# A change to a kernel

A Trainium2 kernel in raw Bass. Each change is traced through the code before it is run; then its result is given, and at the end why.

## The inputs

From the reference program:

~~~python
D_MODEL = 1024
BATCH = 1
SEQ = 256
DEPTH = 2
DEC_BATCH = 1
DEC_SEQ = 64
PAST_LEN = 256
CHUNK = 64
Q_BLOCK = 128
EPS = 1e-6
NEG_INF = -1e30
H_A = 4
DK_A = 32
DV_A = 64
GLA_RANK = 16
GLA_TAU = 16.0
H_D = 4
DK_D = 64
DV_D = 128
H_R = 4
DK_R = 64
DV_R = 64
ROPE_BASE = 10000.0
D_FF = 2816
W_GLA = H_A * DV_A
W_DIFF = H_D * DV_D
W_RET = H_R * DV_R
D_MIX = W_GLA + W_DIFF + W_RET
IN_SPLITS = (GLA_RANK, H_A * DK_A, H_A * DK_A, W_GLA, W_GLA,
             2 * H_D * DK_D, 2 * H_D * DK_D, W_DIFF,
             H_R * DK_R, H_R * DK_R, W_RET, W_RET)
D_IN = 3344
kernel_name = 'hymba_gla_diff_retention_macaron_step'
_drawn_inputs = setup_inputs
def setup_inputs(seed: int = 0) -> dict:
    key = jax.random.key(seed)
    ks = jax.random.split(key, 24)
    f32 = jnp.float32
    def nrm(k, shape, scale):
        return jax.random.normal(k, shape, f32) * scale
    def gain(k, shape):
        return 1.0 + 0.05 * jax.random.normal(k, shape, f32)
    return {
        'x_prompt': nrm(ks[0], (BATCH, SEQ, D_MODEL), 1.0),
        'x_sample': nrm(ks[1], (DEC_BATCH, DEC_SEQ, D_MODEL), 1.0),
        'cache_diff_k': nrm(ks[2], (DEPTH, DEC_BATCH, PAST_LEN, H_D, 2 * DK_D), 1.0),
        'cache_diff_v': nrm(ks[3], (DEPTH, DEC_BATCH, PAST_LEN, H_D, DV_D), 1.0),
        'state_gla': nrm(ks[4], (DEPTH, DEC_BATCH, H_A, DK_A, DV_A), 1.0),
        'state_ret': nrm(ks[5], (DEPTH, DEC_BATCH, H_R, DK_R, DV_R), 1.0),
        'ffn1_norm_pre': gain(ks[6], (DEPTH, D_MODEL)),
        'ffn1_w_up': nrm(ks[7], (DEPTH, D_MODEL, 2 * D_FF), D_MODEL ** -0.5),
        'ffn1_w_down': nrm(ks[8], (DEPTH, D_FF, D_MODEL), D_FF ** -0.5),
        'ffn1_norm_post': gain(ks[9], (DEPTH, D_MODEL)),
        'mix_norm_pre': gain(ks[10], (DEPTH, D_MODEL)),
        'w_in': nrm(ks[11], (DEPTH, D_MODEL, D_IN), D_MODEL ** -0.5),
        'w_gla_a2': nrm(ks[12], (DEPTH, GLA_RANK, H_A * DK_A), GLA_RANK ** -0.5),
        'b_gla_a': nrm(ks[13], (DEPTH, H_A * DK_A), 0.1),
        'gla_norm': gain(ks[14], (DEPTH, H_A, DV_A)),
        'diff_lambda': nrm(ks[15], (DEPTH, 4, DK_D), 0.1),
        'diff_subln': gain(ks[16], (DEPTH, DV_D)),
        'ret_norm': gain(ks[17], (DEPTH, H_R, DV_R)),
        'w_out': nrm(ks[18], (DEPTH, D_MIX, D_MODEL), D_MIX ** -0.5),
        'mix_norm_post': gain(ks[19], (DEPTH, D_MODEL)),
        'ffn2_norm_pre': gain(ks[20], (DEPTH, D_MODEL)),
        'ffn2_w_up': nrm(ks[21], (DEPTH, D_MODEL, 2 * D_FF), D_MODEL ** -0.5),
        'ffn2_w_down': nrm(ks[22], (DEPTH, D_FF, D_MODEL), D_FF ** -0.5),
        'ffn2_norm_post': gain(ks[23], (DEPTH, D_MODEL)),
    }
def setup_inputs(seed=0):
    import zlib
    import numpy as np
    out = dict(_drawn_inputs(seed))
    spreads = {}
    factors = {'diff_lambda': 3.473}
    for name, (base, spread) in spreads.items():
        noise = np.random.default_rng([zlib.crc32(name.encode()), seed]).standard_normal(out[name].shape)
        drawn = base * np.exp(spread * noise) if base else spread * noise
        out[name] = jnp.asarray(drawn.astype(out[name].dtype))
    for name, factor in factors.items():
        out[name] = (out[name] * factor).astype(out[name].dtype)
    return out
~~~

## The kernel

This version passes the check below. Parts that the changes do not touch are left out, as marked.

~~~python
from contextlib import ExitStack
import numpy as np
import concourse.bass as bass
from concourse import mybir
F32 = mybir.dt.float32
F32R = mybir.dt.float32r
U8 = mybir.dt.uint8
ACT = mybir.ActivationFunctionType
ALU = mybir.AluOpType
AX = mybir.AxisListType
P = 128
DEPTH, D, D_FF, D_IN = 2, 1024, 2816, 3344
T_P, T_S, PAST = 256, 64, 256
T = T_P + T_S
KD = D // P
KF = D_FF // P
TOK = (0, 128, 192)
EPS = 1e-6
RANK, H, DK_A, DV_A, DK_D, DV_D, DK_R, DV_R = 16, 4, 32, 64, 64, 128, 64, 64
C_BIAS, C_GLA, C_ATT, C_RET, C_LAM, C_ATT1, C_MAPS = 0, 1, 3, 4, 6, 7, 8
PARAMS = 6 * KD + 9
ROW_B = 6 * 2 * KD
ROW_GLA, ROW_ATT, ROW_RET = ROW_B + 2, ROW_B + 6, ROW_B + 8
ROWS = ROW_B + 12
AHEAD_OUT = {3: (6,), 4: (7,), 5: (8, 9), 6: (10,)}
THIRD = ((0, 8), (8, 15), (15, 22))
N_UP, N_DOWN, N_MIX, N_OUT = 2 * KF, 3 * KD, 27, KD
U_F1, U_MIX = 0, N_UP + N_DOWN
U_OUT = U_MIX + N_MIX
U_F2 = U_OUT + N_OUT
UNITS = U_F2 + N_UP + N_DOWN
SLOTS = 6
X_IN_BANK = (4, 5, 7)
X_BANK, Y_BANK = (0, 1, 4, 5, 7, 6), (0, 1, 4, 5, 7, 2)
G_F1, G_MIX = 0, KF + KD
G_OUT = G_MIX + N_MIX
G_F2 = G_OUT + N_OUT
GROUPS = G_F2 + KF + KD
GK, GQ, GV, RQ, RK, RV, GR, RG = 0, 1, 2, 4, 6, 8, 22, 24
DQ, DKK, DV = (10, 13, 16, 19), (11, 14, 17, 20), (12, 15, 18, 21)
NZ = 22
PLACE = [sum(j not in DQ for j in range(i)) for i in range(26)]
W_IN_TILE = (1, 0, 2, 3, 18, 19, 20, 21, 22, 23, 6, 10, 14, 7, 11, 15, 8, 12, 16, 9, 13, 17, 4, 5, 24, 25)
ROW_AT = {0: (0, 0, 2), 1: (0, 2, 2), 2: (0, 4, 1), 6: (64, 0, 2), 7: (64, 2, 2), 3: (64, 4, 1)}
SQUARE_PAIRS = ((0, 6), (1, 7), (2, 3))
HEAD_ROWS = 5
HEAD_ORDER = (2, 3, 0, 1, 4, 6, 5, 7)
LATE_HI = (2, 3)
SPREAD_BANK = (3, 5, 4, 5, 4, 5, 4, 5)
STAT_OF = {"b": 4, "c": 5}
STAT_BANK = {"b": 4, "c": 6}
LEVELS = (128, 64, 32, 16, 8, 4, 2, 1, 0)
SPLITS = DKK + DV + (GV, GV + 1, RV, RV + 1)
ATT = [(h, b) for h in range(H) for b in range(3)]
KEYS = (1, 2, 3)
BIAS_AT = (0, 128, 384)
OPENING = 4
WARM = (512, 512, 256)
PIECES = 8
G_BANK = tuple(v if v < OPENING + 2 else (v - OPENING - 2) % 3 for v in range(N_MIX))
G_PRIOR = tuple(max([w for w in range(v) if G_BANK[w] == G_BANK[v]], default=None) for v in range(N_MIX))
def tile_steps(v, *cuts):
    at = (0,) + cuts + (KD,)
    return [("part", v, a, b) for a, b in zip(at, at[1:])]
P8 = {v: tile_steps(v, 4) for v in range(OPENING, N_MIX)}
SCHEDULE = (
# ... lines 67 to 166 left out
MILESTONES = milestones()
READER = {"tok": ("act", "tok"), "ret_kt": ("act", "ret_kt"), "ketok": ("act", "ketok"), "ret_s": ("dve", "ret_s"),
          "ret_o": ("dve", "ret_o"), "ret_mu": ("dve", "ret_xc"), "stat": ("act", "sqrt_")}
SHARED = [(kind, "" if not arg else arg[0]) for kind, *arg in SCHEDULE
          if kind in READER and (kind, *arg) not in (("stat", "b"), ("stat", "c"))]
def constants():
    parts, at = [], {}
    def add(name, a):
        at[name] = (sum(x.shape[1] for x in parts), a.shape[1])
        parts.append(a.astype(np.float32))
# ... lines 177 to 181 left out
    add("lam", np.tile(np.concatenate([lam, 1.0 - lam])[None, :], (P, 1)))
# ... lines 183 to 201 left out
    def bias(qp, kp):
        return np.where(kp[None, :] // 64 <= qp[:, None] // 64, -np.abs(qp[:, None] - kp[None, :]), -1e30)
# ... lines 204 to 223 left out
def build(nc, ins, outs, table_at):
    ctx = ExitStack()
    with ctx:
        def sb(name, shape, dt=F32):
            return ctx.enter_context(nc.sbuf_tensor(name, shape, dt))
        def sem(name):
            return ctx.enter_context(nc.semaphore(name))
# ... lines 231 to 236 left out
        NCONST = sum(n for _, n in table_at.values())
        FIRST = table_at["cos"][0]
        N_PAR = 16 * 9
# ... lines 240 to 246 left out
        gains = [par[:, l, 0:6 * KD].rearrange("p (a k) -> p a k", a=6) for l in range(DEPTH)]
# ... lines 248 to 256 left out
        def placer(start):
            here = [start]
            def place(name, shape, dt=F32):
                size = (1 if dt == U8 else 4) * int(np.prod(shape[1:]))
                t = nc.alloc_sbuf_tensor_at(name, shape, dt, offset=here[0])
                here[0] += (size + 31) // 32 * 32
                return t
            return place, here
        place, here = placer(base)
        xn_h = place("xn_h", [P, KD, T], F32R)
# ... lines 267 to 291 left out
        gv_tok = place("gv_tok", [P, 3, 256])
        gk_tok = place("gk_tok", [P, 3, P])
# ... lines 294 to 325 left out
        ps = ctx.enter_context(nc.psum_tensor("ps", [P, 8, 512], F32))
# ... lines 327 to 329 left out
        def half(i, hf):
            return i, slice(hf * 512, hf * 512 + 512)
        def slot(l, u):
            return (l * UNITS + u) % SLOTS
        def C(name):
            a, n = table_at[name]
            return const[:, a:a + n]
# ... lines 337 to 351 left out
        evac = sem("evac")
        x_new = sem("x_new")
        y_norm = sem("y_norm")
        xn_hi, xn_lo = sem("xn_hi"), sem("xn_lo")
# ... lines 356 to 380 left out
        def mark(who, instruction, name):
            reached[who] = reached[who] % len(MILESTONES[who]) + 1
            assert place_of[who][name] == reached[who], (who, name, MILESTONES[who][reached[who] - 1])
            instruction.then_inc(mix[who], 1)
        def after(e, l, who, name):
            e.wait_ge(mix[who], l * len(MILESTONES[who]) + place_of[who][name])
        def then_pass(e):
            e.sem_inc(passed, 1)
        block = ctx.enter_context(nc.Block())
        rearr = lambda t: t[:, :, :].rearrange("p a b -> p (a b)")
        def low_rank(t, c):
            return t[:, :].rearrange("p (k c) -> p k c", c=P)[:, :, c:c + RANK]
        @block.sync
        def _(sp):
            def load(l, u, s, src, k):
                sp.wait_ge(w_used, l * UNITS + u + 1)
                sp.dma_start(raw[s][:, 0:k * P].rearrange("p (k c) -> p k c", k=k), src).then_inc(raw_in[s], 16)
            def columns(w, l, c, r0=0, r1=D):
                return w[l, r0:r1, c].rearrange("(k p) c -> p k c", p=P)
            def up_pair(l, u0, w_up, q, i):
                for g in range(2):
                    u = 2 * q + g
                    load(l, 6 * i + (u0 + u), slot(l, u0 + u), columns(w_up, l, bass.ds(3 * P * i + (g * D_FF + q * P), P)), KD)
            def ffn(l, u0, w_up, w_down, i0=0):
                with sp.Fori(i0, KF // 3) as i:
                    for q in range(3):
                        up_pair(l, u0, w_up, q, i)
                up_pair(l, u0, w_up, 0, KF // 3)
                with sp.Fori(0, KD // 2) as i:
                    for b in range(2):
                        for t, (a, z_) in enumerate(THIRD):
                            u = u0 + N_UP + 3 * b + t
                            load(l, 6 * i + u, slot(l, u), columns(w_down, l, bass.ds(2 * P * i + b * P, P), a * P, z_ * P), z_ - a)
# ... lines 414 to 464 left out
        def landed(l, u):
            return 16 * ((l * UNITS + u) // SLOTS + 1)
        def blocks_of(u):
            if U_F1 + N_UP <= u < U_MIX or U_F2 + N_UP <= u < UNITS:
                a, z_ = THIRD[(u - (U_F1 if u < U_MIX else U_F2) - N_UP) % 3]
                return z_ - a
            return KD
        def hi(act, l, u, i=0):
            if u >= UNITS:
                l, u = l + 1, u - UNITS
            if l < DEPTH:
                s, cols = slot(l, u), blocks_of(u) * P
                act.wait_ge(raw_in[s], 16 * i + landed(l, u))
                if u == U_MIX:
                    act.activation(low_rank(w_h[s], 0), low_rank(raw[s], 0), ACT.Copy).then_inc(w_hi, 1)
                else:
                    act.activation(w_h[s][:, 0:cols], raw[s][:, 0:cols], ACT.Copy).then_inc(w_hi, 1)
        def lo(dve, l, u, i=0):
            if u >= UNITS:
                l, u = l + 1, u - UNITS
            if l < DEPTH:
                s, cols = slot(l, u), blocks_of(u) * P
                dve.wait_ge(w_hi, 6 * i + (l * UNITS + u + 1))
                if u == U_MIX:
                    dve.tensor_tensor(low_rank(w_h[s], 32), low_rank(raw[s], 0), low_rank(w_h[s], 0), ALU.subtract).then_inc(w_lo, 1)
                else:
                    dve.tensor_tensor(w_l[s][:, 0:cols], raw[s][:, 0:cols], w_h[s][:, 0:cols], ALU.subtract).then_inc(w_lo, 1)
        @block.gpsimd
        def _(pool):
            def add_y(l, m):
                for k in range(1, KD):
                    pool.wait_ge(y_norm, (l * 3 + m) * KD + k + 1)
                    pool.tensor_tensor(x[:, k, :], x[:, k, :], y[:, k, :], ALU.add).then_inc(x_new, 1)
            def first_sum_x():
                for k in range(1, KD - 2):
                    pool.wait_ge(sq_x, k + 1)
                    if k > 1:
                        pool.wait_ge(x_add, k - 1)
                    i = pool.tensor_tensor(ssum_x[:, :], y[:, 0, :] if k == 1 else ssum_x[:, :], y[:, k, :], ALU.add)
                    i.then_inc(x_add if k < KD - 3 else x_sum_hi, 1)
            def sum_x(l, n):
                for k in range(5, KD):
                    pool.wait_ge(sq_x, (l * 3 + n) * KD + k + 1)
                    if k > 5:
                        pool.wait_ge(x_add, (l * 3 + n) * 2 + 2 + k - 5)
                    i = pool.tensor_tensor(ssum_x[:, :], y[:, 4, :] if k == 5 else ssum_x[:, :], y[:, k, :], ALU.add)
                    i.then_inc(x_add if k < KD - 1 else x_sum_hi, 1)
            def dist(l, n):
                c = LEVELS[n]
                cols = slice(0, T_P if c >= 64 else T)
                after(pool, l, "pool", f"qk{n - 2}")
                v = decay[:, cols].rearrange("p (b c) -> p b c", c=2 * c)
                mark("pool", pool.tensor_tensor(wgt[n % 2][:, cols].rearrange("p (b c) -> p b c", c=2 * c), v,
                                                v[:, :, c - 1:c].broadcast_to([P, v.shape[1], 2 * c]), ALU.subtract), f"dist{n}")
            def qk(l, n):
                cols = slice(0, T_P if LEVELS[n] >= 64 else T)
                after(pool, l, "act", f"weight{n}")
                if n >= 2:
                    after(pool, l, "pe", f"level{n - 2}")
                halves = lambda t: t.rearrange("p (b h c) -> p b h c", h=2, c=LEVELS[n])
                for side, tile in ((0, GK), (1, GQ)):
                    i = pool.tensor_tensor(halves(qk_w[n % 2][:, side, cols])[:, :, side, :], halves(z[:, tile, cols])[:, :, side, :],
                                           halves(wgt[n % 2][:, cols])[:, :, side, :], ALU.mult)
                mark("pool", i, f"qk{n}")
            pool.memset(a2[:, :, :], 0.0).then_inc(zeroed, 1)
            pool.memset(pick[:, :, :].bitcast(F32), 0.0).then_inc(zeroed, 1)
            for l in range(DEPTH):
# ... lines 532 to 566 left out
                pool.memset(minus_half[:, :], -0.5)
                pool.memset(gk_tok[:, 2, :], 0.0)
                pool.memset(rk_tok[:, 2, :], 0.0)
                pool.memset(near[:, :, :], 0.0)
# ... lines 571 to 575 left out
                for kind, *arg in SCHEDULE:
                    n = arg[0] if arg else None
                    if kind == "weight":
                        qk(l, n)
                        if n < 6:
                            dist(l, n + 2)
                    elif kind == "tok" and n == 7:
                        after(pool, l, "act", "tok7")
                        then_pass(pool)
                        for t, name in ((dk_tok, "k"), (dv_tok, "v")):
# ... lines 586 to 589 left out
                            pool.dma_start(o[bass.ds(l, 1), 0].rearrange("a p h d -> p (a h d)"),
                                           t[64:128, 2, :, :].rearrange("p h d -> p (h d)")).then_inc(kv_stored, 16)
                    elif kind == "root" and n != "a":
                        after(pool, l, "dve", f"var_{n}")
                        mark("pool", pool.tensor_tensor(inv_h[:, STAT_OF[n] - 4, :], var_h[:, STAT_OF[n] - 4, :], minus_half[:, :], ALU.pow),
                             f"inv_{n}")
                add_y(l, 1)
                sum_x(l, 2)
                after(pool, l, "dve", "states")
                then_pass(pool)
                for i, name in enumerate(("prompt", "sample")):
# ... lines 601 to 613 left out
        def _(pe):
            pe.sem_inc(w_used, SLOTS)
            def product(out, s, blk, xh, xl, first, last):
                w = slice(blk * P, blk * P + P)
                pe.matmul(out, w_h[s][:, w], xl, start=first, stop=False)
                pe.matmul(out, w_l[s][:, w], xh, start=False, stop=False)
                return pe.matmul(out, w_h[s][:, w], xh, start=False, stop=last)
            def tile_part(s, bank, k0, k1, order=range(KD), xh=xn_h, xl=xn_l):
                for i in range(k0, k1):
                    k = order[i]
                    mm = product(ps[:, bank, 0:T], s, k, xh[:, k, :], xl[:, k, :], i == 0, i == KD - 1)
                if k1 == KD:
                    mm.then_inc(w_used, 1)
            def opening_step(l, u0, n, i, order=range(KD), xh=xn_h, xl=xn_l):
                k = order[i]
                out = lambda t: ps[:, t, 0:T]
                block = lambda w, t: w[slot(l, u0 + t)][:, k * P:(k + 1) * P]
                pe.wait_ge(w_hi, l * UNITS + u0 + OPENING)
                pe.wait_ge(xn_hi, (l * 4 + n) * KD + i + 1)
                for t in range(OPENING):
                    pe.matmul(out(t), block(w_h, t), xh[:, k, :], start=i == 0, stop=False)
                pe.wait_ge(w_lo, l * UNITS + u0 + OPENING)
                for t in range(OPENING):
                    if u0 + t != U_MIX:
                        pe.matmul(out(t), block(w_l, t), xh[:, k, :], start=False, stop=False)
                pe.wait_ge(xn_lo, (l * 4 + n) * KD + i + 1)
                for t in range(OPENING):
                    mm = pe.matmul(out(t), block(w_h, t), xl[:, k, :], start=False, stop=i == KD - 1)
                    if i == KD - 1:
                        mm.then_inc(w_used, 1)
            def opening(l, u0, n, m):
                for i in range(KD // 2):
                    opening_step(l, u0, n, i)
                if u0 == U_MIX:
                    low_rank_and_next(l, n)
                for t in range(2 if u0 == U_MIX else 0, OPENING):
                    if t == OPENING - 1:
                        stat_x(l, m)
                    for i in range(KD // 2, KD):
                        if t == 0:
                            pe.wait_ge(xn_lo, (l * 4 + n) * KD + i + 1)
                        tile_part(slot(l, u0 + t), t, i, i + 1)
            def low_rank_and_next(l, n):
                rest = range(KD // 2, KD)
                block = lambda w, t, k: w[slot(l, U_MIX + t)][:, k * P:(k + 1) * P]
                for k in rest:
                    pe.wait_ge(xn_hi, (l * 4 + n) * KD + k + 1)
                    pe.matmul(ps[:, 0, 0:T], block(w_h, 0, k), xn_h[:, k, :], start=False, stop=False)
                    pe.matmul(ps[:, 1, 0:T], block(w_h, 1, k), xn_h[:, k, :], start=False, stop=False)
                    pe.matmul(ps[:, 1, 0:T], block(w_l, 1, k), xn_h[:, k, :], start=False, stop=False)
                for t in range(2):
                    for k in rest:
                        if t == 0:
                            pe.wait_ge(xn_lo, (l * 4 + n) * KD + k + 1)
                        mm = pe.matmul(ps[:, t, 0:T], block(w_h, t, k), xn_l[:, k, :], start=False, stop=k == KD - 1)
                    mm.then_inc(w_used, 1)
            def stat_x(l, m):
                pe.wait_ge(x_sum, l * 3 + m + 1)
                pe.matmul(ps_stat[:, 0:T], C("ones").broadcast_to([P, P]), ssum[:, :], start=True, stop=True).then_inc(x_stat, 1)
            def stat_y(l, m):
                pe.wait_ge(y_acc, (l * 3 + m + 1) * (KD - 1) + 2)
                for i in range(3):
                    pe.matmul(ps_stat[:, i:i + 1], ssum[:, TOK[i]:TOK[i] + P], C("ones")[:, 0:1], start=i == 0, stop=False,
                              skip_group_check=True)
                pe.wait_ge(y_sq, (l * 3 + m + 1) * KD)
                for i in range(3):
                    mm = pe.matmul(ps_stat[:, i:i + 1], sq[1][:, TOK[i]:TOK[i] + P], C("ones")[:, 0:1], start=False, stop=True,
                                   skip_group_check=True)
                mm.then_inc(ss_mm, 1)
            def gla_state(l):
                pe.wait_ge(evac, l * GROUPS + G_OUT + 5)
                after(pe, l, "act", "ketok")
                for i in range(2):
                    pe.matmul(ps[:, 4, 0:256], gk_tok[:, i, :], gv_tok[:, i, :], start=i == 0, stop=i == 1)
                mark("pe", pe.matmul(ps[:, 4, 256:512], gk_tok[:, 2, :], gv_tok[:, 2, :], start=True, stop=True,
                                     skip_group_check=True), "gla_state")
            def ret_state(l):
                pe.wait_ge(evac, l * GROUPS + G_OUT + 6)
                after(pe, l, "act", "ret_kt1")
                after(pe, l, "act", "tok11")
                for j in range(2):
                    c = slice(j * P, (j + 1) * P)
                    for i in range(2):
                        pe.matmul(ps[:, 5, 2 * j * P:(2 * j + 1) * P], rk_tok[:, i, c], rv_tok[:, i, c], start=i == 0, stop=i == 1,
                                  skip_group_check=True)
                    mm = pe.matmul(ps[:, 5, (2 * j + 1) * P:(2 * j + 2) * P], rk_tok[:, 2, c], rv_tok[:, 2, c],
                                   start=True, stop=True, skip_group_check=True)
                mark("pe", mm, "ret_state")
            def spread(l, m):
                if m == 1:
                    gla_state(l)
                else:
                    pe.matmul(ps_rs[:, 0:256], C("ident"), const[:, 0:256], start=True, stop=True)
                pe.wait_ge(inv_out, l * 3 + m + 1)
                for i in range(3):
                    mm = pe.matmul(ps_rs[:, TOK[i]:TOK[i] + P], inv[:, i:i + 1].broadcast_to([P, P]), C("ident"),
                                   start=True, stop=True)
                mm.then_inc(rs_mm, 1)
            def keep_busy(n):
                for _ in range(n):
                    pe.matmul(ps_stat[:, 128:384], C("ident"), const[:, 0:256], start=True, stop=True, skip_group_check=True)
            def ffn(l, u0, g0, norm, n, m):
                def up_pair(i, q, free):
                    pe.wait_ge(w_lo, 6 * i + (l * UNITS + u0 + 2 * q + 2))
                    if free:
                        pe.wait_ge(evac, 3 * i + (l * GROUPS + g0 + q - 2))
                    for g in range(2):
                        tile_part(slot(l, u0 + 2 * q + g), 2 * q + g, 0, KD)
                if l == 0 and norm == 0:
                    first_opening()
                else:
                    opening(l, u0, n, m)
                    if norm == 4:
                        after(pe, l, "act", "state_copies")
                    up_pair(0, 2, False)
                with pe.Fori(1, KF // 3) as i:
                    for q in range(3):
                        up_pair(i, q, True)
                up_pair(KF // 3, 0, True)
                def down_pair(i):
                    for b in range(2):
                        pe.wait_ge(evac, 2 * i + (l * GROUPS + g0 + KF + b - 1))
                        for t, (a, z_) in enumerate(THIRD):
                            u = u0 + N_UP + 3 * b + t
                            pe.wait_ge(w_lo, 6 * i + (l * UNITS + u + 1))
                            pe.wait_ge(hid_lo, (l * 2 + norm // 4) * KF + z_)
                            for k in range(a, z_):
                                mm = product(ps[:, 2 + b, 0:T], slot(l, u), k - a, hid_h[:, k, :], hid_l[:, k, :], k == 0, k == KF - 1)
                            mm.then_inc(w_used, 1)
                with pe.Fori(0, KD // 2 - 1) as i:
                    down_pair(i)
                last = l == DEPTH - 1 and norm == 4
                if last:
                    pe.wait_ge(evac, l * GROUPS + g0 + KF)
                    turned(x, X_BANK, 0, KD, x_turn)
                down_pair(KD // 2 - 1)
                stat_y(l, norm // 2)
                if last:
                    pe.wait_ge(evac, l * GROUPS + g0 + KF + KD - 1)
                    pe.wait_ge(x_turned, 6)
                    turned_rows(0)
                    pe.wait_ge(evac, l * GROUPS + g0 + KF + KD)
                    turned_rows(1)
                else:
                    spread(l, norm // 2)
                    if norm == 0:
                        turn_past_keys(l)
                        keep_busy(2)
                    else:
                        keep_busy(4)
            def turn_past_keys(l):
                pe.wait_ge(past_keys_in, (l + 1) * 16)
                for n in range(2):
                    for h in range(H):
                        mm = pe.transpose(ps_m[:, n, h * P:(h + 1) * P], kc_raw[:, n, h * P:(h + 1) * P], C("ident"))
                    mark("pe", mm, f"kct{n}")
            def turned(t, banks, k0, k1, done):
                for k in range(k0, k1):
                    for i in range(3):
                        mm = pe.transpose(ps[:, banks[2 * i + k // 4], (k % 4) * P:(k % 4) * P + P], t[:, k, TOK[i]:TOK[i] + P],
                                          C("ident"))
                    if k % 4 == 3:
                        mm.then_inc(done, 1)
            def turned_rows(hf):
                for i in (2, 0, 1):
                    for k in range(4 * hf, 4 * hf + 4):
                        mm = pe.transpose(ps[:, Y_BANK[2 * i + hf], (k % 4) * P:(k % 4) * P + P], y[:, k, TOK[i]:TOK[i] + P], C("ident"))
                    mm.then_inc(y_turn, 1)
            def turn_x(k):
                if k % 2 == 0:
                    pe.wait_ge(x_chunk[k // 2], 32)
                if k >= 3:
                    pe.wait_ge(x_new, k - 2)
                for i in (2, 0, 1):
                    mm = pe.transpose(ps[:, X_IN_BANK[k % 3], TOK[i]:TOK[i] + P], x_in[:, i, k * P:(k + 1) * P], C("ident"))
                mm.then_inc(x_mm, 1)
            def first_block(t, k):
                g, q = t % 2, t // 2
                return slice((k % 2 * 4 + g * 2 + q) * P, (k % 2 * 4 + g * 2 + q + 1) * P)
            def first_step(k):
                s = k // 2
                pe.wait_ge(w_hi if k % 2 else first_hi, s + 1)
                pe.wait_ge(xn_hi, k + 1)
                for t in range(OPENING):
                    pe.matmul(ps[:, t, 0:T], w_h[s][:, first_block(t, k)], xn_h[:, k, :], start=k == 0, stop=False)
                pe.wait_ge(w_lo if k % 2 else first_lo, s + 1)
                for t in range(OPENING):
                    pe.matmul(ps[:, t, 0:T], w_l[s][:, first_block(t, k)], xn_h[:, k, :], start=False, stop=False)
                pe.wait_ge(xn_lo, k + 1)
                for t in range(OPENING):
                    mm = pe.matmul(ps[:, t, 0:T], w_h[s][:, first_block(t, k)], xn_l[:, k, :], start=False, stop=k == KD - 1)
                if k % 2:
                    mm.then_inc(w_used, 1)
            def first_opening():
# ... lines 808 to 825 left out
                for t in range(OPENING, OPENING + 2):
                    def part(w, v, k0, k1, first=False, last=False):
                        for k in range(k0, k1):
                            mm = pe.matmul(ps[:, t, 0:T], w[:, k * P:(k + 1) * P], v[:, k, :], start=first and k == 0,
                                           stop=last and k == KD - 1)
                        return mm
                    pe.wait_ge(w_hi, t + 1)
                    part(w_h[t], xn_h, 0, KD, first=True)
                    part(w_h[t], xn_l, 0, KD)
                    pe.wait_ge(w_lo, t + 1)
                    part(w_l[t], xn_h, 0, KD, last=True).then_inc(w_used, 1)
                    if t == OPENING:
                        pe.wait_ge(first_consts, 16)
# ... lines 839 to 841 left out
            def heads_out(bank, j, sc, v_tok, s0, q0):
                pair = (2 * j, 2 * j + 1)
                out = lambda h: ps[half_rows(h), bank, :]
                v = lambda h, i: v_tok[:, i, h * 64:(h + 1) * 64]
                s = lambda h: sc[:, h, :, :].rearrange("p b c -> p (b c)")
                for h in pair:
                    pe.matmul(out(h)[:, 0:256], v(h, 0), s(h)[:, 256:512], start=True, stop=False, skip_group_check=True)
                for h in pair:
                    pe.matmul(out(h)[:, 128:256], v(h, 1), s(h)[:, 0:128], start=False, stop=False, skip_group_check=True)
                for h in pair:
                    pe.matmul(out(h)[:, 256:320], v(h, 2), s(h)[:, 192:256], start=False, stop=False, skip_group_check=True)
                return pe.matmul(ps[:, bank, 256:320], s0[:, j, :], q0, start=False, stop=True, skip_group_check=True)
            def shared_free(l, kind, n=""):
                i = SHARED.index((kind, n))
                if i:
                    who, name = READER[SHARED[i - 1][0]]
                    after(pe, l, who, f"{name}{SHARED[i - 1][1]}")
                else:
                    pe.wait_ge(evac, l * GROUPS + G_MIX + OPENING)
            def mixer_step(l, kind, n):
# ... lines 862 to 903 left out
                elif kind == "gla_o":
                    after(pe, l, "act", "placed")
                    pe.wait_ge(states_in, (l + 1) * 96)
                    mark("pe", heads_out(5 + n, n, scores, gv_tok, s0_a, q_s[:, :]), f"gla_o{n}")
                elif kind == "ret_s":
                    after(pe, l, "dve", "rot3")
                    after(pe, l, "dve", f"ret_s{n - 1}" if n else "score8")
                    shared_free(l, kind, n)
                    q, k = z[:, RQ + n, :], z[:, RK + n, :]
                    for at, w, si, ti, st in ((256, 256, 0, 0, True), (0, 128, P, P, False), (128, 128, TOK[2], TOK[2], False)):
                        for hh, bank in ((0, 3), (1, 7)):
                            r = half_rows(hh)
# ... lines 916 to 953 left out
                elif kind == "att_o":
# ... lines 955 to 962 left out
                    for kt in range(KEYS[b]):
                        v = vc[:, kt, h * P:(h + 1) * P] if b == 2 and kt < 2 else dv_tok[:, kt, h, :]
                        mm = pe.matmul(ps[:, 7, b * P:(b + 1) * P], v, probs_t[:, kt, :], start=b == 0, stop=kt == b, skip_group_check=True)
                    mark("pe", mm, f"att_o{n}")
# ... lines 967 to 1002 left out
            for l in range(DEPTH):
                ffn(l, U_F1, G_F1, 0, 0, 0)
                opening(l, U_MIX, 1, 1)
                pe.wait_ge(tables_loaded, PIECES * 16)
                pe.wait_ge(pick_loaded, 64)
                for kind, *arg in SCHEDULE:
                    if kind == "part":
                        v, k0, k1 = arg
                        if k0 == 0:
                            pe.wait_ge(w_lo, l * UNITS + U_MIX + v + 1)
                            if G_PRIOR[v] is not None:
                                pe.wait_ge(evac, l * GROUPS + G_MIX + G_PRIOR[v] + 1)
                            if G_BANK[v] in (4, 5):
                                after(pe, l, "act", f"kct{G_BANK[v] - 4}")
                        tile_part(slot(l, U_MIX + v), G_BANK[v], k0, k1)
                    else:
                        mixer_step(l, kind, arg[0] if arg else None)
                for v in range(OPENING, N_OUT):
                    pe.wait_ge(w_lo, l * UNITS + U_OUT + v + 1)
                    if v >= 6:
                        pe.wait_ge(evac, l * GROUPS + G_OUT + v - 5)
                    tile_part(slot(l, U_OUT + v), v % 6, 0, KD, HEAD_ORDER, xw_h, xw_l)
                stat_y(l, 1)
                spread(l, 1)
                ret_state(l)
                keep_busy(1)
                ffn(l, U_F2, G_F2, 4, 3, 2)
        @block.scalar
        def _(act):
            act.dma_start(const[:, 0:P], ins["tables"][:, 0:P]).then_inc(ident_loaded, 16)
            act.dma_start(par_in[0:DEPTH * KD, :], ins["ffn1_norm_pre"].rearrange("l (k p) -> (l k) p", p=P)).then_inc(gain_loaded, 16)
            for c in range(KD // 2):
                cols = slice(2 * c * P, 2 * (c + 1) * P)
                act.dma_start(x_in[64:128, 2, cols], ins["x_sample"][0, :, cols]).then_inc(x_chunk[c], 16)
            act.preload_act_table(ACT.Sqrt)
            def tile(t, k):
                return t[:, k, :] if isinstance(k, int) else t[:, bass.ds(k, 1), :].rearrange("p a t -> p (a t)")
            def split_hi(l, n, k, src, gain):
                scale = 1.0 if gain is None else gains[l][:, gain, k:k + 1]
                dst = xw_h if gain is None else xn_h
                act.activation(dst[:, k, :], src[:, k, :], ACT.Copy, scale=scale).then_inc(xn_hi, 1)
            def root_x(l, m):
                act.wait_ge(x_stat, l * 3 + m + 1)
                act.activation(sq[0][:, :], ps_stat[:, 0:T], ACT.Sqrt, scale=1.0 / D).then_inc(x_root, 1)
            def root_y(l, m, half):
                act.wait_ge(ss_mm, l * 3 + m + 1)
                act.activation(var[:, 0:3], ps_stat[:, 0:3], ACT.Sqrt, scale=(4.0 if half else 1.0) / D).then_inc(ss_sqrt, 1)
            def first_half_hi(k):
                s, c = k // 2, slice(k % 2 * 512, k % 2 * 512 + 512)
                act.wait_ge(raw_in[s] if k % 2 else raw_first[s], 16)
                act.activation(w_h[s][:, c], raw[s][:, c], ACT.Copy).then_inc(w_hi if k % 2 else first_hi, 1)
            def pre(l, n, norm, m, u0):
                def square(k):
                    act.activation(y[:, k, :], x[:, k, :], ACT.Square).then_inc(sq_x, 1)
                for k in range(KD):
                    if l == 0 and n == 0:
                        first_half_hi(k)
                        if k == 0:
                            act.wait_ge(params, 1)
                    act.wait_ge(x_new, (l * 3 + m) * KD + k + 1)
                    split_hi(l, n, k, x, norm)
                    if l == 0 and n == 0 and k == KD - 1:
                        hi(act, l, u0 + 4)
                    if k:
                        square(k - 1)
                square(KD - 1)
                for v in (5,) if l == 0 and n == 0 else (4, 5):
                    hi(act, l, u0 + v)
                if n == 1:
                    past_keys(l)
                if n == 3:
                    state_copies(l)
                act.preload_act_table(ACT.Sqrt)
                root_x(l, m)
            def past_keys(l):
                for n in range(2):
                    after(act, l, "pe", f"kct{n}")
                    mark("act", act.activation(kc_t[:, :, n * P:(n + 1) * P], ps_m[:, n, :].rearrange("p (h c) -> p h c", h=H),
                                               ACT.Copy), f"kct{n}")
            def state_copies(l):
                for i, name in enumerate(("gla", "ret")):
                    after(act, l, "pe", f"{name}_state")
                    copy = act.activation(st_raw[:, i, :], ps[:, 4 + i, :], ACT.Copy)
                mark("act", copy, "state_copies")
            def y_tile(l, m, i, phase, bank, b, gain, used):
                y_square(l, m, phase, bank, b, used)
                y_copy(l, m, i, bank, gain)
            def y_square(l, m, phase, bank, b, used):
                act.wait_ge(w_used, used)
                act.wait_ge(y_acc, l * 3 * (KD - 1) + (m + (phase * (KD - 1) + 1)))
                act.activation(sq[b][:, :], ps[:, bank, 0:T], ACT.Square).then_inc(y_sq, 1)
            def y_copy(l, m, i, bank, gain):
                scale = gains[l][:, gain, m:m + 1] if i is None else gains[l][:, gain, bass.ds(m, 1)]
                act.activation(tile(y, m), ps[:, bank, 0:T], ACT.Copy, scale=scale).then_inc(evac, 1)
            def ffn(l, u0, norm, n):
                f, phase = norm // 4, norm // 2
                pre(l, n, norm, phase, u0)
                act.preload_act_table(ACT.Silu)
                def up_step(i, q, ahead, late):
                    for u in ahead:
                        hi(act, l, u0 + u, i)
                    v = 3 * i + q
                    act.wait_ge(up_mul, v + (l * 2 + f) * KF + 1)
                    act.activation(gate[q][:, :], gate[q][:, :], ACT.Silu).then_inc(silu, 1)
                    for u in late:
                        hi(act, l, u0 + u, i)
                    act.wait_ge(prod, v + (l * 2 + f) * KF + 1)
                    act.activation(tile(hid_h, v), up[q][:, :], ACT.Copy).then_inc(hid_hi, 1)
                up_step(0, 0, (6, 7), ())
                up_step(0, 1, (8,), ())
                up_step(0, 2, (9,), (10,))
                with act.Fori(1, KF // 3 - 1) as i:
                    for q in range(3):
                        up_step(i, q, (2 * q + 5,), (2 * q + 6,))
                for v in range(KF - 4, KF):
                    s, u = v % 3, u0 + 2 * v
                    hi(act, l, u + 5)
                    act.wait_ge(up_mul, (l * 2 + f) * KF + v + 1)
                    act.activation(gate[s][:, :], gate[s][:, :], ACT.Silu).then_inc(silu, 1)
                    hi(act, l, u + 6)
                    act.wait_ge(prod, (l * 2 + f) * KF + v + 1)
                    act.activation(hid_h[:, v, :], up[s][:, :], ACT.Copy).then_inc(hid_hi, 1)
                d0 = u0 + N_UP
                if l == 0 and f == 0:
                    act.wait_ge(params, 2)
                with act.Fori(0, KD // 2 - 1) as i:
                    for b in range(2):
                        for t in range(2):
                            hi(act, l, d0 + 3 * b + t + 5, i)
                        y_tile(l, 2 * i + b, i, phase, 2 + b, b, norm + 1, 6 * i + (SLOTS + l * UNITS + d0 + 3 * b + 3))
                        hi(act, l, d0 + 3 * b + 7, i)
                m = KD - 2
                last = l == DEPTH - 1 and f == 1
                if last:
                    for hf in range(2):
                        act.wait_ge(x_turn, hf + 1)
                        for i in range(3):
                            r, c = half(i, hf)
                            act.activation(x_out[:, r, c], ps[:, X_BANK[2 * i + hf], :], ACT.Copy).then_inc(x_turned, 1)
                for t in range(2):
                    hi(act, l, d0 + 3 * m + t + 5)
                y_tile(l, m, None, phase, 2, 0, norm + 1, SLOTS + l * UNITS + d0 + 3 * m + 3)
                for t in range(3):
                    hi(act, l, d0 + 3 * m + t + 7)
                act.preload_act_table(ACT.Sqrt)
                y_tile(l, m + 1, None, phase, 3, 1, norm + 1, SLOTS + l * UNITS + d0 + 3 * m + 6)
                root_y(l, phase, True)
            def mixer_step(l, kind, n):
                bank3 = ps[:, 3, :]
                rows3 = bank3[:, 0:3 * P].rearrange("p (i c) -> p i c", i=3)
                if kind == "tok":
                    dst = dk_tok[:, :, n, :] if n < 4 else dv_tok[:, :, n - 4, :] if n < 8 else \
                        (gv_tok if n < 10 else rv_tok)[:, :, n % 2 * P:(n % 2 + 1) * P]
                    after(act, l, "pe", f"tok{n}")
                    mark("act", act.activation(dst, rows3, ACT.Copy), f"tok{n}")
# ... lines 1158 to 1203 left out
                elif kind == "ketok":
                    after(act, l, "pe", "ketok")
                    act.activation(gk_tok[:, 0:2, :], rows3[:, 0:2, :], ACT.Copy)
                    mark("act", act.activation(gk_tok[64:128, 2, :], rows3[64:128, 2, :], ACT.Copy), "ketok")
                elif kind == "ret_kt":
# ... lines 1209 to 1246 left out
                elif kind == "gates":
                    pair = z[:, PLACE[RG if n else GR]:PLACE[RG if n else GR] + 2, :]
                    act.wait_ge(evac, l * GROUPS + G_MIX + N_MIX)
                    mark("act", act.activation(pair, pair, ACT.Silu), f"gates{n}")
                elif kind == "hi" or kind == "spread" and n not in LATE_HI:
                    after(act, l, "dve", f"head{n}")
                    split_hi(l, 2, n, y, None)
                    if n == LATE_HI[-1]:
                        act.preload_act_table(ACT.Silu)
# ... lines 1256 to 1258 left out
            for l in range(DEPTH):
# ... lines 1260 to 1267 left out
                for kind, *arg in SCHEDULE:
                    if kind == "part":
                        if arg[2] == KD and arg[0] + 5 < N_MIX + OPENING:
                            hi(act, l, U_MIX + arg[0] + 5)
                    else:
                        mixer_step(l, kind, arg[0] if arg else None)
                for v in range(N_OUT):
                    y_square(l, v, 1, v % 6, v % 2, SLOTS + l * UNITS + U_OUT + v + 1)
                    if v == N_OUT - 1:
                        hi(act, l, U_F2 + 3)
                        root_y(l, 1, False)
                    y_copy(l, v, None, v % 6, 3)
                    if v == 0:
# ... lines 1281 to 1296 left out
        def _(dve):
# ... lines 1298 to 1300 left out
            def copy_x(k):
                dve.wait_ge(x_mm, k + 1)
                dve.tensor_copy(x[:, k, :], ps[:, X_IN_BANK[k % 3], 0:T]).then_inc(x_new, 1)
            def first_half_lo(k):
                s, c = k // 2, slice(k % 2 * 512, k % 2 * 512 + 512)
                dve.wait_ge(w_hi if k % 2 else first_hi, s + 1)
                dve.tensor_tensor(w_l[s][:, c], raw[s][:, c], w_h[s][:, c], ALU.subtract).then_inc(w_lo if k % 2 else first_lo, 1)
            def other_params():
                dve.wait_ge(par_mm, 2)
                rows = ps_m[:, 3, 0:ROWS]
                dve.tensor_copy(par[:, :, 0:6 * KD].rearrange("p l (n k) -> p n l k", n=6)[:, 1:6, :, :],
                                rows[:, 2 * KD:ROW_B].rearrange("p (n l k) -> p n l k", n=5, l=DEPTH))
                for at, r, w in ((C_BIAS, ROW_B, 1), (C_GLA, ROW_GLA, 2), (C_ATT, ROW_ATT, 1), (C_RET, ROW_RET, 2)):
                    i = dve.tensor_copy(par[:, :, 6 * KD + at:6 * KD + at + w],
                                        rows[:, r:r + DEPTH * w].rearrange("p (l w) -> p l w", w=w))
                i.then_inc(params, 1)
                dve.drain()
            def lambda_sums():
                dve.wait_ge(lam_loaded, 48)
                dve.wait_ge(first_consts, 16)
                lam_v = lam_in[:, :, :, :].rearrange("p l (a b) d -> p (l a) b d", b=2)
                dve.tensor_tensor(lam_p[:, :, :], lam_v[:, :, 0, :], lam_v[:, :, 1, :], ALU.mult)
                for l in range(DEPTH):
                    dve.tensor_scalar(smalls[l][:, C_ATT1:C_ATT1 + 1], smalls[l][:, C_ATT:C_ATT + 1],
                                      C("lam")[:, DEPTH + l:DEPTH + l + 1], None, ALU.mult)
                dve.drain()
                dve.tensor_reduce(lam_e[:, :], lam_p[:, :, :], axis=AX.X, op=ALU.add).then_inc(lam_s, 1)
# ... lines 1328 to 1338 left out
                    dve.tensor_scalar(smalls[l][64:128, C_MAPS:C_MAPS + 1], smalls[l][64:128, C_LAM:C_LAM + 1], -1.0, None, ALU.mult)
                dve.drain()
            def tile(t, k):
                return t[:, k, :] if isinstance(k, int) else t[:, bass.ds(k, 1), :].rearrange("p a t -> p (a t)")
            def split_lo(l, n, k, src, gain, at):
                dve.wait_ge(xn_hi, l * 32 + (8 * n + at + 1))
                if gain is None:
                    i = dve.tensor_tensor(xw_l[:, k, :], src[:, k, :], xw_h[:, k, :], ALU.subtract)
                else:
                    i = dve.scalar_tensor_tensor(xn_l[:, k, :], src[:, k, :], gains[l][:, gain, k:k + 1], xn_h[:, k, :],
                                                 ALU.mult, ALU.subtract)
                i.then_inc(xn_lo, 1)
            def inverse_y(l, m):
                dve.wait_ge(ss_sqrt, l * 3 + m + 1)
                dve.reciprocal(inv[:, 0:3], var[:, 0:3]).then_inc(inv_out, 1)
            def root_y(l, m):
                inverse_y(l, m)
                dve.wait_ge(rs_mm, l * 3 + m + 1)
            def add_first(k):
                dve.tensor_tensor(y[:, k, :], y[:, k, :], ps_rs[:, 0:T], ALU.mult).then_inc(y_norm, 1)
            def post(l, n, norm, copied=None):
                add_first(0)
                dve.drain()
                dve.tensor_tensor(x[:, 0, :], x[:, 0, :], y[:, 0, :], ALU.add).then_inc(x_new, 1)
                add_first(1)
                add_first(2)
                for k in range(KD):
                    if n == 1 and k == KD // 2:
                        after(dve, l, "pe", "kct1")
                    split_lo(l, n, k, x, norm, k)
                    if k + 3 < KD:
                        if k + 3 == KD - 1 and copied is not None:
                            dve.wait_ge(evac, copied)
                        add_first(k + 3)
            def sum_x(l, m):
                dve.wait_ge(sq_x, (l * 3 + m) * KD + 4)
                dve.scalar_tensor_tensor(ssum[:, :], y[:, 0, :], D * EPS / P, y[:, 1, :], ALU.add, ALU.add)
                dve.drain()
                dve.tensor_tensor(ssum[:, :], ssum[:, :], y[:, 2, :], ALU.add)
                dve.drain()
                dve.tensor_tensor(ssum[:, :], ssum[:, :], y[:, 3, :], ALU.add)
                dve.drain()
                dve.wait_ge(x_sum_hi, l * 3 + m + 1)
                dve.tensor_tensor(ssum[:, :], ssum[:, :], ssum_x[:, :], ALU.add).then_inc(x_sum, 1)
            def root_x(l, m):
                dve.wait_ge(x_root, l * 3 + m + 1)
                dve.reciprocal(rs[:, :], sq[0][:, :])
                dve.drain()
            def first_begin():
# ... lines 1388 to 1402 left out
                root_x(0, 0)
            def begin(l, n, norm, m, u0, copied=None):
                post(l, n, norm, copied)
                sum_x(l, m)
                for v in (4, 5):
                    lo(dve, l, u0 + v)
                root_x(l, m)
            def add_square(l, m, phase, b):
                dve.drain()
                dve.wait_ge(y_sq, l * 3 * KD + (m + (phase * KD + 1)))
                dve.tensor_tensor(ssum[:, :], ssum[:, :], sq[b][:, :], ALU.add).then_inc(y_acc, 1)
            def ffn(l, u0, g0, norm):
                f, phase = norm // 4, norm // 2
                def up_step(i, q, ahead, late):
                    v = 3 * i + q
                    dve.wait_ge(w_used, 6 * i + (SLOTS + l * UNITS + u0 + 2 * q + 2))
                    dve.tensor_tensor(gate[q][:, :], ps[:, 2 * q, 0:T], rs[:, :], ALU.mult).then_inc(up_mul, 1)
                    dve.tensor_tensor(up[q][:, :], ps[:, 2 * q + 1, 0:T], rs[:, :], ALU.mult).then_inc(evac, 1)
                    for u in ahead:
                        lo(dve, l, u0 + u, i)
                    dve.drain()
                    dve.wait_ge(silu, v + (l * 2 + f) * KF + 1)
                    dve.tensor_tensor(up[q][:, :], up[q][:, :], gate[q][:, :], ALU.mult).then_inc(prod, 1)
                    for u in late:
                        lo(dve, l, u0 + u, i)
                    dve.wait_ge(hid_hi, v + (l * 2 + f) * KF + 1)
                    dve.tensor_tensor(tile(hid_l, v), up[q][:, :], tile(hid_h, v), ALU.subtract).then_inc(hid_lo, 1)
                up_step(0, 0, (6, 7), ())
                up_step(0, 1, (8,), ())
                up_step(0, 2, (9,), (10,))
                if l == 0 and f == 0:
                    other_params()
                    lambda_sums()
                if f == 1:
                    new_states(l)
                with dve.Fori(1, KF // 3 - 1) as i:
                    for q in range(3):
                        up_step(i, q, (2 * q + 5,), (2 * q + 6,))
                for v in range(KF - 4, KF):
                    s, u = v % 3, u0 + 2 * v
                    dve.wait_ge(w_used, SLOTS + l * UNITS + u + 2)
                    dve.tensor_tensor(gate[s][:, :], ps[:, 2 * s, 0:T], rs[:, :], ALU.mult).then_inc(up_mul, 1)
                    dve.tensor_tensor(up[s][:, :], ps[:, 2 * s + 1, 0:T], rs[:, :], ALU.mult).then_inc(evac, 1)
                    lo(dve, l, u + 5)
                    dve.drain()
                    dve.wait_ge(silu, (l * 2 + f) * KF + v + 1)
                    dve.tensor_tensor(up[s][:, :], up[s][:, :], gate[s][:, :], ALU.mult).then_inc(prod, 1)
                    lo(dve, l, u + 6)
                    dve.wait_ge(hid_hi, (l * 2 + f) * KF + v + 1)
                    dve.tensor_tensor(hid_l[:, v, :], up[s][:, :], hid_h[:, v, :], ALU.subtract).then_inc(hid_lo, 1)
                dve.memset(ssum[:, :], D * EPS / P)
                d0 = u0 + N_UP
                with dve.Fori(0, KD // 2 - 1) as i:
                    for b in range(2):
                        for t in range(2):
                            lo(dve, l, d0 + 3 * b + t + 5, i)
                        add_square(l, 2 * i + b, phase, b)
                        lo(dve, l, d0 + 3 * b + 7, i)
                m = KD - 2
                for t in range(2):
                    lo(dve, l, d0 + 3 * m + t + 5)
                add_square(l, m, phase, 0)
                for t in range(3):
                    lo(dve, l, d0 + 3 * m + t + 7)
                if l == DEPTH - 1 and f == 1:
                    rows_out(l, phase)
                else:
                    root_y(l, phase)
                    dve.wait_ge(evac, l * GROUPS + g0 + KF + KD)
            def new_states(l):
# ... lines 1473 to 1481 left out
                for j in range(2):
                    for hh in range(2):
# ... lines 1484 to 1487 left out
                        i = dve.scalar_tensor_tensor(st_r[r, 1, j, :], s0_r[r, j, 64 * hh:64 * hh + 64], g,
                                                     st_raw[r, 1, at + P:at + P + 64], ALU.mult, ALU.add)
                mark("dve", i, "states")
            def rows_out(l, m):
                dve.wait_ge(ss_sqrt, l * 3 + m + 1)
                dve.reciprocal(inv[:, 0:3], var[:, 0:3]).then_inc(inv_out, 1)
                dve.drain()
                dve.wait_ge(x_turned, 6)
                for hf in range(2):
                    for i in range(2):
                        dve.wait_ge(y_turn, 3 * hf + 2 + i)
                        r, c = half(i, hf)
                        dve.scalar_tensor_tensor(x_out[:, r, c], ps[:, Y_BANK[2 * i + hf], :], inv[:, i:i + 1], x_out[:, r, c],
                                                 ALU.mult, ALU.add).then_inc(y_rows, 1)
# ... lines 1502 to 1700 left out
_INS = ["x_prompt", "x_sample", "cache_diff_k", "cache_diff_v", "state_gla", "state_ret",
# ... lines 1702 to 1704 left out
_OUTS = {
# ... lines 1706 to 1711 left out
def kernel(**inputs):
# ... lines 1713 to 1719 left out
    for name in _INS + ["tables", "masks"]:
        a = _np.ascontiguousarray(tables if name == "tables" else masks if name == "masks" else inputs[name])
        arrays[f"in_{name}_dram"] = a
        ins[name] = nc.dram_tensor(f"in_{name}_dram", a.shape, _mybir.dt.from_np(a.dtype), kind="ExternalInput").ap()
    for name, shape in _OUTS.items():
        outs[name] = nc.dram_tensor(f"out_{name}_dram", shape, F32, kind="ExternalOutput").ap()
# ... lines 1726 to 1729 left out
~~~

## The check

Each version is built for the chip and then run in the instruction-level simulator with its race detector on. The run must end, and the outputs must be finite and agree with the reference within bounds. A version can fail by a data race, a semaphore race, a deadlock, NaN or inf, wrong values, a read of memory that it has not written, or a refusal by the build. The simulator fills memory that was never written with NaN and refuses most reads of bytes that still belong to an earlier tile. The race detector takes semaphore waits and drains, with what follows from them, as order. Queue order serves between TensorE's matmuls and transposes, except in the row-tile case below; on another engine it does not order a compute instruction's write after an earlier compute instruction's read, whatever the distance. It also counts as data races, when nothing orders them, two engines on one PSUM bank and 32-partition quadrant, reads included; two matmuls from different row tiles of one tiling mode into one bank and quadrant; and two Pool instructions in which different Q7 cores both read or both write the same 16 partitions, the cores being counted from each operand's start partition. A wait on an engine's compute instruction covers its earlier compute instructions. Most reads of SBUF or PSUM bytes last written under another tensor's name are refused, padding included.

## Change 1, to the kernel above

~~~diff
--- before.py
+++ after.py
@@ -1060,7 +1060,8 @@
                         if k == 0:
                             act.wait_ge(params, 1)
                     act.wait_ge(x_new, (l * 3 + m) * KD + k + 1)
-                    split_hi(l, n, k, x, norm)
+                    if k or l == 0 and n == 0:
+                        split_hi(l, n, k, x, norm)
                     if l == 0 and n == 0 and k == KD - 1:
                         hi(act, l, u0 + 4)
                     if k:
@@ -1360,6 +1361,8 @@
                 add_first(0)
                 dve.drain()
                 dve.tensor_tensor(x[:, 0, :], x[:, 0, :], y[:, 0, :], ALU.add).then_inc(x_new, 1)
+                dve.drain()
+                dve.tensor_scalar(xn_h[:, 0, :], x[:, 0, :], gains[l][:, norm, 0:1], None, ALU.mult).then_inc(xn_hi, 1)
                 add_first(1)
                 add_first(2)
                 for k in range(KD):
~~~

### Trace

1. Hunks.
 - Hunk 1 (`pre`, scalar engine): `split_hi(l, n, k, x, norm)` is skipped at k=0 unless l==0 and n==0. This removes one write of `xn_h[:,0,:]` and one `xn_hi` increment per later call. The `x_new` wait stays.
 - Hunk 2 (`post`, vector engine): after the add into `x[:,0,:]`, a drain, then a `tensor_scalar` x[:,0] * gain into `xn_h[:,0,:]`, which increments `xn_hi`.

2. Do the counts still add up? With l=0, n=0, ACT gives 8 increments. For n=1, DVE gives 1 and ACT 7, total 16. For n=2, the heads use `split_hi(l, 2, n, y, None)`, whose source is `y`; that path is untouched and gives 8 (24). For n=3, it is 1+7 (32). For l=1, n=0, 1+7 gives 40. `opening_step` waits for `(l * 4 + n) * KD + i + 1`, so 9 at n=1, i=0 and 33 at l=1, n=0. Both are met. The calls pair up if `post` serves every case except the first. `begin` calls `post`; `first_begin` is partly left out, but the first x comes from `copy_x`, with no y to add. Counts agree.

3. Two engines now increment `xn_hi`. Can ACT's k=1 increment arrive before DVE's k=0 one and let PE read an old `xn_h[:,0]`? ACT at k=1 waits `x_new` >= (l*3+m)*8+2. Pool supplies that after `pool.wait_ge(y_norm, ... + k + 1)`, which is the increment of `add_first(1)`. On DVE, `add_first(1)` stands after the new instruction, and a wait on an engine's compute instruction covers its earlier compute instructions. So the new write and its increment finish before ACT's k=1 split. Order holds: 9 is always DVE's, 10 always ACT's.

4. Is DVE's increment ordered after ACT's previous group? Before `post`, DVE waits `ss_sqrt` in `inverse_y`. ACT's `root_y` stands behind every earlier `split_hi` in ACT's queue, the late heads included, so all earlier `xn_hi` increments are covered. Earlier PE waits on `xn_hi` precede `rs_mm`, which DVE waits for before `post`. No stale wait can be met by the new increment.

5. Write after read on `xn_h[:,0,:]`. Its PE readers are the previous up products and the mixer tiles, `opening_step` included. All lie before `spread`, whose last matmul increments `rs_mm`, and DVE waits for that. At n=1 the down products and `stat_y` also lie between. DVE's own earlier reader, `split_lo(k=0)`, is followed by drains in `sum_x` and by the drains in `post`. Closed.

6. `xn_h` sits in a region laid out by `placer`; could it share bytes with another buffer? The layout lines are left out. What ACT's own order gave the old write must now reach DVE. ACT's accesses up to `root_y` are covered by `ss_sqrt`. In the mixer's output loop only `y_copy` for v=7 is printed behind `root_y`, and it writes `y[:,7,:]`, not `xn_h`. `ret_state` on PE comes after `rs_mm`, but the old ACT write, which needed only `x_new` from DVE, was equally unordered with it. Nothing printed gives a new conflict. ACT lines 1281 to 1296 are left out.

7. Read after write. `x[:,0,:]` is written by the add, then `dve.drain()`, then read: ordered. `split_lo(0)` reads `xn_h[:,0,:]` after waiting `xn_hi` >= l*32+8n+1, the new instruction's own completion. PE waits for the same value. ACT's `square(0)` only reads x and writes `y[:,0,:]`; the DVE read of y[:,0] was the add, whose `x_new` ACT waits for. The new instruction does not touch y. `x[:,0,:]` is next written by the next `post`, many drains later.

8. Legality and value. Inputs are SBUF fp32, `[P, T]` with T=320; the scalar is a `[P,1]` fp32 pointer, as in the `lam` `tensor_scalar`. `gains[l][:, norm, 0:1]` is the operand `split_lo` already reads on DVE, and rows 1 to 5 are copied by DVE in `other_params`. The output is F32R. DVE computes in fp32 and converts at the output, and `xn_l` takes the remainder from the stored `xn_h`, so even a different rounding is compensated. The Trainium skill does not say how F32R rounds on each engine. No PSUM is touched. A 2-port mode may block Pool for a while, which is only time.

9. Cycle? The new instruction has no wait. ACT's kept k=0 wait is met by the unchanged `x_new` increment. PE at i=0 waits on DVE alone. None.

10. Forecast: it passes. The riskiest access is the DVE write and increment at k=0 beside ACT's k=1 increment. It is closed by Pool's `wait_ge(y_norm, ...)`, fed by `add_first(1)` behind the new instruction. Residual doubt lies in the hidden layout and F32R rounding.

Verdict before the run: it passes the check (chance of passing: 88 in 100).

### Result

The version failed with a data race.

~~~text
PsumBankConflict: PSUM bank conflict (core 0): PE WRITE(ps) and the earlier Activation READ(ps) both use PSUM bank 1, partitions 0-31, and nothing orders them: the earlier instruction is Activation instruction #334 and engine PE is only synchronized with Activation instructions through #333.
Prior Instruction I-7665 : ACT Activation out=[dt.float32@y_set+2240:[[2560, 128], [1, 320]]] in=[dt.float32@ps_set+512:[[4096, 128], [1, 320]], 0, dt.float32@par_set+31:[[114, 128], [1, 1]], 0] func=ActivationFunctionType.Copy  update:S[evac]++1
Current Instruction I-3373 :  PE Matmult out=[dt.float32@ps_set+512:[[4096, 128], [1, 320]]] in=[dt.float32r@xn_h_55_set:[[2560, 128], [1, 320]], dt.float32r@w_h2_set:[[1024, 128], [1, 128]]] start_tensor_calc=True stop_tensor_calc=False tile_size=(128, 128) tile_position=(0, 0) 
~~~

## Trying a fix

PE's write is the i=0, t=1 matmul of `opening_step` in `ffn(l, U_F2, G_F2, 4, 3, 2)`: bank 1, slot 2 = 104 % 6, `xn_h` at k=0. Activation #334 is `y_copy(0, 7, None, 1, 3)`: `y` offset 2240 = 7*320, gain 31 = 3*8+7, bank 7 % 6. ACT issues it behind `root_y`, so `rs_mm` and `inv_out` cover ACT only up to that root, likely #333. Formerly ACT's k=0 `split_hi`, behind that copy, gave the `xn_hi` count PE awaits; the guard `if k or l == 0 and n == 0:` moved it to DVE. A repair must order PE after the eighth output copy: `evac` at `l * GROUPS + G_F2`, 65 here. A PE wait before `opening` leaves DVE's early split undelayed. Other ffn tails copy before `root_y`.

~~~diff
--- before.py
+++ after.py
@@ -723,4 +723,5 @@
                     first_opening()
                 else:
+                    pe.wait_ge(evac, l * GROUPS + g0)
                     opening(l, u0, n, m)
                     if norm == 4:
~~~

The wait covers the bank 1 read before the first opening matmul. At l=1, norm 0 it asks for 95, already reached. The next `evac` increment comes from DVE's `up_step`, which waits for `w_used` from this opening, so no uncounted increment races. ACT's last copy needs only earlier PE work, so no cycle arises. The remaining risk is a hidden ordering in ACT lines 1281 to 1296 or the layout, first exercised in layer 1; it looks small. Chance of passing: 90 in 100.

The patched version passed the check.

The run confirms that the wait closes the bank conflict in the simulator; the patched version was not run on a chip. The patch cures the fault and keeps DVE's split. PE's bank 0 matmul now waits too, an overlap given up. At l=1, norm 0 the wait is redundant. "Needs only earlier PE work" is false: the copy's queue also waits for `y_acc` from DVE and `raw_in` from DMA. "First exercised in layer 1" is false: the output loop that the left-out ACT lines continue from, and the norm 4 wait, both run in layer 0 already.

## Why change 1 failed

Two engines may not use one PSUM bank and quadrant unordered, reads included: the check's rule. The Trainium skill's PSUM page has a chip raise `PSUM_COLLISION` and corrupt reads when such accesses overlap; the overlap was not timed. Before the change, ACT's queue order protected the bank. PE's `w_hi` wait ends at `hi(act, l, U_F2 + 3)`, before the root, and DVE's `wait_ge(evac, copied)` follows the moved increment.

The trace in hindsight. Step 6 went wrong. It named the exact instruction, "only `y_copy` for v=7 is printed behind `root_y`", then checked only its destination: "it writes `y[:,7,:]`, not `xn_h`". Its source, `ps[:, bank, 0:T]`, was never held against the banks that `opening_step` overwrites, `ps[:, t, 0:T]` for t = 0 to 3. So "Nothing printed gives a new conflict" is false, and step 10 wrongly leaves the doubt to the hidden layout and F32R rounding. Step 8's "No PSUM is touched" is true of the new instruction, yet the moved increment guarded PSUM.

Step 9's "PE at i=0 waits on DVE alone" is false: PE also waits on `w_hi`, which ACT increments. Tracing that wait would have shown that its last counted increment stands before `root_y` and the v=7 copy, so that it did not cover the copy either. The patched version adds that missing `evac` wait and leaves the DVE split in place.

The counts in steps 2 and 3 are right, but a correct count says nothing of what the old increment's engine order covered.

To carry over. When a semaphore increment moves to another engine, list the earlier instructions of the old engine that its waiters relied on, reads of PSUM included, and find for each another order, by waits, by drains or, between TensorE's matmuls and transposes (row tiles apart), by the queue, before a conflicting access to its bytes or its bank.
